# A change to a kernel

A Trainium2 kernel in raw Bass. Each change is traced through the code before it is run; then its result is given, and at the end why.

## The inputs

From the reference program:

~~~python
D_MODEL = 2048
BATCH = 1
SEQ = 256
DEPTH = 1
DEC_BATCH = 8
DEC_SEQ = 8
PAST_LEN = 1024
PAGE_SIZE = 128
ATT_HEADS = 8
HEAD_DIM = 128
ATT_W = ATT_HEADS * HEAD_DIM
SSM_W = D_MODEL - ATT_W
SSM_GROUP = 16
SSM_GROUPS = SSM_W // SSM_GROUP
SSM_STATE = 64
D_FF = 5632
CONV_W = 3
Q_BLOCK = 128
N_MOD = 6
IN_COLS = 3 * ATT_W + SSM_W + 2 * D_MODEL
DN_ALPHA = (2.0 * DEPTH) ** 0.25
DN_BETA = (8.0 * DEPTH) ** -0.25
LN_EPS = 1e-5
SB_BIAS_LO = -7.0
SB_BIAS_HI = -5.0
kernel_name = 'stick_breaking_s5_hybrid_step'
~~~

The reference program's inputs, by name, type and shape:

~~~text
x_prompt: float32 [1, 256, 2048]
x_sample: float32 [8, 8, 2048]
cache_k: float32 [1, 80, 128, 8, 128]
cache_v: float32 [1, 80, 128, 8, 128]
state_ssm_re: float32 [1, 8, 64, 64]
state_ssm_im: float32 [1, 8, 64, 64]
state_conv: float32 [1, 8, 2, 11264]
page_table: int32 [8, 8]
c_prompt: float32 [1, 2048]
c_sample: float32 [8, 2048]
w_ada: float32 [1, 2048, 12288]
b_ada: float32 [1, 12288]
w_in: float32 [1, 2048, 8192]
w_att_br: float32 [1, 1024, 2048]
w_ssm_br: float32 [1, 1024, 2048]
w_out: float32 [1, 2048, 2048]
sb_bias: float32 [1, 8]
ssm_a_re: float32 [1, 64, 64]
ssm_a_im: float32 [1, 64, 64]
ssm_log_dt: float32 [1, 64]
ssm_b_re: float32 [1, 64, 64, 16]
ssm_b_im: float32 [1, 64, 64, 16]
ssm_c_re: float32 [1, 64, 16, 64]
ssm_c_im: float32 [1, 64, 16, 64]
ssm_d: float32 [1, 1024]
w_glu: float32 [1, 1024, 1024]
b_glu: float32 [1, 1024]
ln1_g: float32 [1, 2048]
ln1_b: float32 [1, 2048]
w_up: float32 [1, 2048, 11264]
conv_w: float32 [1, 3, 11264]
conv_b: float32 [1, 11264]
w_down: float32 [1, 5632, 2048]
ln2_g: float32 [1, 2048]
ln2_b: float32 [1, 2048]
~~~

## The kernel

This version passes the check below. Parts that the changes do not touch are left out, as marked.

~~~python
import math
import concourse.bass as bass
from concourse import mybir
P = 128
F32 = mybir.dt.float32
F32R = mybir.dt.float32r
I32 = mybir.dt.int32
ALU = mybir.AluOpType
ACT = mybir.ActivationFunctionType
ds = bass.ds
D = 2048
NP = 256
SB, ST = 8, 8
T = NP + SB * ST
HEADS, HD = 8, 128
AW = HEADS * HD
SW = D - AW
GROUPS, GC, GS = 64, 16, 64
FF = 5632
PAGE, PAGES = 128, 8
KD = D // P
KA = AW // P
JF = FF // P
MODS = 6
NC = 1 + SB
CHUNK = 8
CP = NP // CHUNK
CT = CP + SB
GB = P // GC
BATCHES = GROUPS // GB
# ... lines 31 to 40 left out
RING = 4
# ... lines 42 to 44 left out
class Own:
    def __init__(self, eng, sem):
        self.eng, self.sem, self.count, self.index = eng, sem, 0, None
    def begin(self, index, per_pass, first=0):
        self.index, self.per_pass, self.k, self.first = index, per_pass, 0, first
    def end(self, passes):
        assert self.k == self.per_pass, (self.k, self.per_pass)
        self.count, self.index = self.count + passes * self.per_pass, None
    def mark(self, instruction):
        instruction.then_inc(self.sem, 1)
        if self.index is None:
            self.count += 1
        else:
            self.k += 1
    def settle(self):
        at = self.count if self.index is None else self.index * self.per_pass + (self.count - self.first * self.per_pass + self.k)
        self.eng.wait_ge(self.sem, at)
    def step(self, instruction):
        self.mark(instruction)
        self.settle()
def hybrid_step(nc, x_prompt, x_sample, cache_k, cache_v, state_ssm_re, state_ssm_im, state_conv, page_table,
# ... lines 66 to 71 left out
    S = {}
    def sem(name):
        S[name] = nc.alloc_semaphore(name)
        return S[name]
    base = (nc.sbuf_base + 127) // 128 * 128
    def at(name, shape, offset, dtype=F32):
        return nc.alloc_sbuf_tensor_at(name, shape, dtype, offset=base + offset)
    CH = T * 4
    small, r_x, r_h = 0, 16384, 16384 + KD * CH
    r_ring = r_h + 2 * KD * CH
    r_split = r_ring + RING * KD * P * 4
    r_u = r_split + 4 * KD * P * 4
    r_q, r_k, r_v = r_u + KA * CH, r_u + 2 * KA * CH, r_u + 3 * KA * CH
    r_vtok = r_v + KA * CH
    r_attl = r_vtok + 3 * AW * 4
    r_tail = r_attl + KA * CH
    mod = at("mod", [P, MODS * KD, NC], small)
    par = at("par", [P, 256], small + 3456)
    cw = at("cw", [P, 3 * 2 * JF + KA], small + 4480)
    ident = at("ident", [P, P], small + 5568)
# ... lines 92 to 101 left out
    xT = at("xT", [P, KD, T], r_x)
    hH, hL = (at(n, [P, KD, T], r_h + i * KD * CH, F32R) for i, n in enumerate(("hH", "hL")))
    ring = [at(f"ring{i}", [P, KD, P], r_ring + i * KD * P * 4) for i in range(RING)]
    wH = [at(f"wH{i}", [P, KD, P], r_split + 2 * i * KD * P * 4, F32R) for i in range(2)]
    wL = [at(f"wL{i}", [P, KD, P], r_split + (2 * i + 1) * KD * P * 4, F32R) for i in range(2)]
    pring = [at(f"pring{i}", [P, KD, P], r_vtok + i * KD * P * 4) for i in range(2)]
    projT = at("projT", [P, 4 * KA, T], r_u)
# ... lines 109 to 135 stand in the diff
    vpage = [at(f"vpage{i}", [P, AW], r_ring + i * 4096) for i in range(PAGES)]
    kpage = [at(f"kpage{i}", [P, AW], o) for i, o in enumerate((r_split, r_split + 4096, r_vtok + 2 * AW * 4))]
    kTp = [at(f"kTp{i}", [P, HEADS, PAGE], r_split + 8192 + i * 4096) for i in range(2)]
    HQ = HEADS * ST
    sz, se, sS, sR = (at(n, [P, PAGES + 1, HQ], r_split + 16384 + i * 2304) for i, n in enumerate(("sz", "se", "sS", "sR")))
    pz, pe_, pS = (at(n, [P, 384], r_split + 25600 + i * 1536) for i, n in enumerate(("pz", "pe_", "pS")))
# ... lines 142 to 180 left out
    gate = [at(f"gate{i}", [P, T], r_tail + i * CH) for i in range(4)]
# ... lines 182 to 197 left out
    bank = [nc.alloc_psum_tensor(f"bank{i}", [P, 512], F32) for i in range(8)]
    u_tok = nc.dram_tensor("u_tok", (T, SW), F32).ap()
    y_tok = nc.dram_tensor("y_tok", (T, SW), F32).ap()
    w1_d = nc.dram_tensor("w1_d", (BATCHES, P, GB * P), F32).ap()
    p_d = nc.dram_tensor("p_d", (BATCHES, P, GB * P), F32).ap()
    gates_d = nc.dram_tensor("gates_d", (2 * KD, P, T), F32).ap()
    taps_d = nc.dram_tensor("taps_d", (P + 112, SW), F32).ap()
# ... lines 205 to 218 left out
    gate_stored, gate_landed = ([sem(f"{n}{i}") for i in range(4)] for n in ("gate_stored", "gate_landed"))
    pring_landed = [sem(f"pring_landed{i}") for i in range(2)]
    uraw_landed, w1_landed, kt_landed, pt_landed, y_stored = ([sem(f"{n}{i}") for i in range(2)] for n in (
        "uraw_landed", "w1_landed", "kt_landed", "pt_landed", "y_stored"))
    kpage_landed = [sem(f"kpage_landed{i}") for i in range(KSLOTS)]
# ... lines 224 to 230 stand in the diff
              ("out", OUT, KD // 4, [KD] * 4)]
    def nth_pair(n):
        return n // 2
    def nth_round(n):
        return (n - GLU) // RING
# ... lines 236 to 257 left out
    def alone(eng):
        eng.sem_inc(S["carried"], 1)
# ... lines 260 to 268 left out
    def samples(ap):
        return ap[:, NP:T].rearrange("p (b t) -> p b t", b=SB)
    def late(t):
        return t[:, NP + 2:EXT].rearrange("p (b t) -> p b t", b=SB)[:, :, 0:ST]
    def per_sample(ap):
        return ap.unsqueeze(2).to_broadcast([P, SB, ST])
# ... lines 275 to 291 left out
    def proj_turns():
        for first, dst in ((0, stage), (3 * KA, vtok), (2 * KA, kstage)):
            for half in range(2):
                for t in range(3):
                    rows = min(P, T - t * P)
# ... lines 297 to 304 left out
        for first in (0, 4, 8):
# ... lines 306 to 308 left out
        for first in range(0, SB * 2, 4):
            yield ([(conv_raw[:, first + r, :], 2 * JF) for r in range(4)], P, conv_st[:, first:first + 4, :])
    def rows_out_turns():
        for first in range(0, NC * 2, 4):
            n = min(4, NC * 2 - first)
            yield [(rows_out[:, first + r, :], P) for r in range(n)], 2 * JF, rows_t[:, first:first + n, :]
    def y_turns():
        for quarter in range(4):
            for t in range(3):
                rows = min(P, T - t * P)
# ... lines 319 to 321 left out
        return sum(w for _, w in sources)
    rows_copied = []
    block = nc.Block()
    with block:
        @block.sync
        def _(sp):
            sp.dma_start(crows[0:1, :], c_prompt).then_inc(S["c_landed"], 16)
            sp.dma_start(crows[1:NC, :], c_sample).then_inc(S["c_landed"], 16)
# ... lines 330 to 333 left out
            def load_unit(n, s, block_no, unit):
                sp.wait_ge(S["unit_done"], n + 1)
                alone(sp)
                sp.dma_start(wide(ring[s]), w_ada_d[unit][:, :, ds(block_no * BLOCK, BLOCK)]).then_inc(unit_landed[s], 16)
            def load_proj(n, s, column):
                sp.wait_ge(S["split_done"], n + (1 + RING - 2))
                alone(sp)
                sp.dma_start(pring[s][:], w_in_d[:, :, ds(column, P)]).then_inc(pring_landed[s], 16)
            lp = S["params_landed"]
            for a, b in ((0, b_ada), (96, ln1_g), (112, ln1_b)):
                n = b.shape[1] // P
                sp.dma_start(pr[a:a + n, 0, :], b[0].rearrange("(r c) -> r c", c=P)).then_inc(lp, 16)
            for a, b in ((0, conv_b), (88, ln2_g), (104, ln2_b), (120, b_glu)):
                n = b.shape[1] // P
# ... lines 348 to 370 stand in the diff
            ck = cache_k[0].rearrange("n t h d -> n t (h d)")
            cv = cache_v[0].rearrange("n t h d -> n t (h d)")
            vs = v_sample[0].rearrange("b t h d -> b t (h d)")
# ... lines 374 to 399 left out
            sp.wait_ge(S["w1_stored"], 16 * BATCHES)
# ... lines 401 to 408 left out
            def load_weights(b, e):
                sp.wait_ge(S["g_done"], b + 1)
                sp.dma_start(W1[e][:], w1_d[ds(b, 1)].rearrange("o p (g m) -> (o p) g m", m=P)).then_inc(w1_landed[e], 16)
# ... lines 412 to 419 left out
            sp.wait_ge(S["g_done"], BATCHES + 2)
            sp.wait_ge(S["taps_stored"], 16 * BATCHES)
            sp.wait_ge(S["p_stored"], 16 * BATCHES)
            def load_out(b, e):
                sp.wait_ge(S["y_done"], b + 1)
                for s in range(CHUNK):
                    a = (CHUNK - 1 - s) * GC
                    sp.dma_start(Kt[e][:, s, :], taps_d[a:a + P, ds(b * P, P)]).then_inc(kt_landed[e], 16)
                sp.dma_start(Pt[e][:], p_d[ds(b, 1)].rearrange("o p (g m) -> (o p) g m", m=P)).then_inc(pt_landed[e], 16)
# ... lines 429 to 434 left out
            for e in range(2):
                sp.wait_ge(y_stored[e], 8 * BATCHES)
            yt = y_tok[0:NP].rearrange("(t p) d -> p t d", p=P)
            sp.dma_start(ytk[:, 0:2, :], yt).then_inc(S["ytk_landed"], 16)
            sp.dma_start(ytk[0:SB * ST, 2, :], y_tok[NP:T]).then_inc(S["ytk_landed"], 16)
            sp.wait_ge(S["y_pre"], KA)
# ... lines 441 to 443 left out
            with sp.Fori(0, KD // 2) as i:
                for cc in range(4):
# ... lines 446 to 448 left out
                    sp.dma_start(gate[cc][:], gates_d[ds(i * 2 + (cc // 2 + cc % 2 * KD), 1)].rearrange("o p t -> (o p) t")).then_inc(gate_landed[cc], 16)
# ... lines 450 to 455 left out
            for q, nj in enumerate(QUARTERS):
                n0 = first_of[f"up{q}"]
                with sp.Fori(0, nj // 2) as i:
                    for cc in range(4):
                        column = (j0 + cc // 2) * P + (cc % 2) * FF
# ... lines 461 to 466 left out
            sp.wait_ge(S["flips_read"], 60)
# ... lines 468 to 470 left out
            for n in range(4):
                sp.wait_ge(S["flips_read"], 63 + 3 * n)
                c = slice(n * 512, n * 512 + 512)
                sp.dma_start(y_prompt[0].rearrange("(t p) d -> p t d", p=P)[:, :, c], ytok[:, 0:2, c]).then_inc(S["y_out"], 16)
                sp.dma_start(y_sample.rearrange("b t d -> (b t) d")[:, c], ytok[0:SB * ST, 2, c]).then_inc(S["y_out"], 16)
# ... lines 476 to 478 left out
        def _(pool):
# ... lines 480 to 499 left out
            own.mark(g.affine_select(out=mn, in_=mn, compare_op=ALU.is_gt, fill=-1.0, base=0,
                                     pattern=[[0, HEADS], [1, ST]], channel_multiplier=-1))
            own.step(g.affine_select(out=sign[:, 0:1], in_=sign[:, 0:1], compare_op=ALU.is_gt, fill=-1.0, base=GS,
# ... lines 503 to 509 stand in the diff
                    return t[:, gs, 1:CHUNK + 1].unsqueeze(3).to_broadcast([P, GB, CHUNK, GC])
                def rows(t):
                    return t[:, gs, :].unsqueeze(2).to_broadcast([P, GB, CHUNK, GC])
# ... lines 513 to 533 stand in the diff
            own.mark(g.memset(sR[:], 0.0))
            own.mark(g.memset(sz[:], 0.0))
            own.mark(g.memset(se[:], 0.0))
            own.mark(g.memset(q_cols[:], 0.0))
            own.mark(g.tensor_tensor(o_sel[:], ident[:, 0:HQ], ident[:, HQ:2 * HQ], ALU.add))
# ... lines 539 to 544 left out
            def store_rows(prompt, sample, src, name):
                pool.dma_start(prompt.rearrange("(t p) c -> p t c", p=P), src[:, 0:2, :]).then_inc(S[name], 16)
                pool.dma_start(sample, src[0:SB * ST, 2, :]).then_inc(S[name], 16)
            pool.wait_ge(S["flips_read"], f + 6)
            store_rows(u_tok[0:NP], u_tok[NP:T], stage, "u_stored")
            pool.wait_ge(S["flips_read"], f + 12)
            store_rows(v_prompt[0, 0].rearrange("t h d -> t (h d)"), v_sample[0].rearrange("b t h d -> (b t) (h d)"), vtok, "v_stored")
            pool.wait_ge(S["flips_read"], f + 18)
            store_rows(k_prompt[0, 0].rearrange("t h d -> t (h d)"), k_sample[0].rearrange("b t h d -> (b t) (h d)"), kstage, "k_stored")
            def attend(i, front=True, back=True):
                j = i - 1
                if back:
# ... lines 557 to 560 left out
                    g.tensor_copy(k_new[:], projT[:, 2 * KA:3 * KA, ds(j * ST + NP, ST)]).then_inc(S["k_staged"], 1)
                if front:
                    pool.wait_ge(S["scored"], i * (PAGES // 2) + 1)
                    g.tensor_copy(q_cols[:, :, 0:ST], projT[:, KA:2 * KA, ds(i * ST + NP, ST)]).then_inc(S["q_staged"], 1)
                if back:
# ... lines 566 to 568 left out
                    for p in range(PAGES - 2, -1, -1):
                        ins = g.tensor_tensor(sR[:, p, :], sR[:, p + 1, :], sS[:, p + 1, :], ALU.add)
                        if p:
                            own.step(ins)
                        else:
                            ins.then_inc(S["s_r"], 1)
# ... lines 575 to 632 left out
            for q, nj in enumerate(QUARTERS):
                with pool.Fori(0, nj // 2) as i:
                    own.begin(i, 8)
                    for cc in range(4):
                        block_no = i * 2 + (j0 + cc // 2 + (cc % 2) * JF)
# ... lines 638 to 641 left out
                        g.tensor_copy(tail[:, :, 0:2], conv_st[:, :, ds(block_no, 1)].rearrange("p (b i) o -> p b (i o)", b=SB)).then_inc(S["halo"], 1)
# ... lines 643 to 656 left out
            for e in range(2):
                pool.wait_ge(y_stored[e], 8 * BATCHES)
        @block.tensor
        def _(pe):
            t = nc.tensor
            turned = [0]
            def turn(turns, ready=None):
                for n, (sources, rows, _) in enumerate(turns):
                    if ready and n in ready:
                        ready[n]()
                    if turned[0] >= 4:
                        pe.wait_ge(S["flips_read"], turned[0] - 3)
                    b, c = bank[4 + turned[0] % 4], 0
                    for src, w in sources:
                        k = src.shape[0]
                        last = t.transpose(b[0:rows, c:c + w], src, ident[0:k, 0:k])
                        c += w
                    last.then_inc(S["flipped"], 1)
                    turned[0] += 1
            pe.sem_inc(S["ada_turned"], 1)
# ... lines 677 to 684 left out
            setup = list(setup_turns())
            turn(setup[:1], {0: lambda: pe.wait_ge(S["silu_ready"], 1)})
            def ada_unit(s, landed, block_no, unit):
                pe.wait_ge(unit_landed[s], landed)
                if unit == 0:
                    pe.wait_ge(S["ada_copied"], block_no + 1)
                    alone(pe)
                for k in range(UNITS):
                    last = t.matmul(bank[2][k * QUAD:(k + 1) * QUAD, :], c_cols[:, unit * UNITS + k, :], wide(ring[s])[:, k, :],
                                    start=(unit == 0), stop=(unit == UNITS - 1))
                last.then_inc(S["unit_done"], 1)
            def ada_turn(block_no):
                pe.wait_ge(S["ada_copied"], block_no + 2)
                pe.wait_ge(S["ada_mod"], block_no + 1)
# ... lines 699 to 728 stand in the diff
                acc = bank[cc % 2][:, 0:T]
                a, b = wH[cc % 2], wL[cc % 2]
                for k in range(K):
                    if ready:
                        pe.wait_ge(ready[0], ready[1] + k + 1)
                    t.matmul(acc, a[:, k, :], high[:, k, :], start=(k == 0), stop=False)
                    t.matmul(acc, a[:, k, :], low[:, k, :], start=False, stop=False)
                    last = t.matmul(acc, b[:, k, :], high[:, k, :], start=False, stop=(k == K - 1))
# ... lines 737 to 747 stand in the diff
            pe.wait_ge(S["consts_ready"], 1)
            pe.wait_ge(S["flips_read"], turned[0])
            q_flat = q_cols[:].rearrange("p h c -> p (h c)")
            flip_banks = ((0, 1), (2, 6))
            def attend(i, front=True, back=True):
# ... lines 753 to 781 left out
                def head_scores():
# ... lines 783 to 791 left out
                    t.matmul(bank[4][:, NP:NP + P], kh[:, P:NP], q[:, P:NP], start=True, stop=True).then_inc(S["pz_done"], 1)
                def sums():
# ... lines 794 to 798 left out
                    t.matmul(bank[4][:, P:NP], ones[:], pS[:, NP:NP + P], start=False, stop=True).then_inc(S["p_cs"], 1)
# ... lines 800 to 802 left out
                def outputs():
# ... lines 804 to 806 left out
                    t.matmul(bank[4][:, P:NP], vh[:, 1, :], pe_[:, NP:NP + P], start=False, stop=True).then_inc(S["p_pv"], 1)
# ... lines 808 to 896 left out
            pe.wait_ge(S["flips_read"], turned[0])
            with pe.Fori(0, BATCHES // 2) as i:
                for e in range(2):
                    b = i * 2 + e
                    pe.wait_ge(S["us_ready"], b + 1)
                    pe.wait_ge(kt_landed[e], i * (16 * CHUNK) + 16 * CHUNK)
# ... lines 903 to 909 left out
            pe.wait_ge(S["y_read"], BATCHES + 2)
            pe.wait_ge(S["ytk_landed"], 32)
            for c in range(KA):
                if c >= 4:
                    pe.wait_ge(S["y_pre"], c - 3)
                for tt in range(3):
                    rows = min(P, T - tt * P)
                    last = t.transpose(bank[4 + c % 4][:, tt * P:tt * P + rows], ytk[0:rows, tt, c * P:(c + 1) * P], ident[0:rows, 0:rows])
                last.then_inc(S["ytk_turned"], 1)
            pe.wait_ge(S["y_ready"], KA)
            passes(pe, "glu", None, 0, lambda i, _: [products(i, GLU, cc, KA, ygH, ygL) for cc in range(4)])
            pe.wait_ge(S["s_ready"], KA)
# ... lines 922 to 924 left out
            def layer_norm(nth):
                for k in range(KD):
                    pe.wait_ge(S["x_pre"], KD * nth + k + 2)
                    last = t.matmul(bank[2][:, 0:T], mean_of[:], xT[:, k, :], start=(k == 0), stop=(k == KD - 1))
                last.then_inc(S["mean_done"], 1)
                for k in range(KD):
                    pe.wait_ge(S["squared"], KD * nth + k + 1)
# ... lines 932 to 947 left out
            turn(y_turns(), {3 * n: lambda n=n: pe.wait_ge(S["normed"], 4 * (n + 1)) for n in range(4)})
        @block.scalar
        def _(act):
# ... lines 951 to 954 left out
            act.sem_inc(S["w_read"], 1)
# ... lines 956 to 958 left out
                act.sem_inc(s, 1)
            act.wait_ge(S["c_landed"], 32)
            a.activation(csil[:], crows[:], ACT.Sigmoid).then_inc(S["prep_act"], 1)
# ... lines 962 to 974 stand in the diff
                a.activation(wH[cc % 2][:, 0:K, :], ring[cc][:, 0:K, :], ACT.Copy).then_inc(S["hi_done"], 1)
            def split_proj(n, e, landed):
                act.wait_ge(pring_landed[e], landed)
                act.wait_ge(S["chunk_done"], n + 1)
                a.activation(wH[e][:], pring[e][:], ACT.Copy).then_inc(S["hi_done"], 1)
# ... lines 980 to 990 left out
            def copy_rows(n, block_no):
                act.wait_ge(S["unit_done"], n + (1 + RING))
                act.wait_ge(S["ada_turned"], block_no + 1)
                a.activation(ada_rows[:], bank[2][:], ACT.Copy).then_inc(S["ada_copied"], 1)
            def ada_pass(i):
                copy_rows(i * UNITS + UNITS - 1, i)
            with act.Fori(0, 2) as i:
                ada_pass(i)
# ... lines 999 to 1030 stand in the diff
                        copy_rows(i * UNITS + (UNITS1 + m), i + 2 * UNITS)
                    act.wait_ge(S["chunk_done"], i * 4 + (m + 3))
                    if gates:
                        if not first:
# ... lines 1035 to 1050 stand in the diff
                def read_page(p):
                    act.wait_ge(S["k_flipped"], i * PAGES + (p + KSLOTS + 1))
                    act.wait_ge(S["scored"], i * (PAGES // 2) + (p // 2 + 1))
                    a.activation(kTp[p % 2][:, 4:8, :].rearrange("p h k -> p (h k)"), bank[1 if p % 2 == 0 else 6][:], ACT.Copy).then_inc(S["kt_act"], 1)
                def copy_scores():
                    act.wait_ge(S["scored"], j * (PAGES // 2) + 5)
                    act.wait_ge(S["z_turned"], j + 1)
                    a.activation(z_rows[:], bank[7][:], ACT.Copy).then_inc(S["z_copied"], 1)
# ... lines 1059 to 1070 left out
                def copy_outputs():
                    act.wait_ge(S["pv_rows"], j + 2)
                    a.activation(o_rows[:], bank[5][:], ACT.Copy).then_inc(S["o_act"], 1)
# ... lines 1074 to 1099 left out
            with act.Fori(0, BATCHES) as i:
                act.wait_ge(S["ug_flipped"], i + 3)
                a.activation(U[:, ds(i * GB, GB), :].rearrange("p g c -> p (g c)"), bank[4][:, 0:GB * CT], ACT.Copy).then_inc(S["u_ready"], 1)
# ... lines 1103 to 1146 left out
            for k in range(KD + 1):
                if k < KD:
                    gain(k, 0, 96, 112, S["gained"])
                if k >= 1:
                    act.wait_ge(S["modulated"], k)
                    a.activation(hH[:, k - 1, :], res[(k - 1) % 2][:], ACT.Copy).then_inc(S["h2_hi"], 1)
            conv = 0
            for q, nj in enumerate(QUARTERS):
                n0 = first_of[f"up{q}"]
                def up_pass(i, next_ks, n0=n0, conv=conv, q=q):
                    for cc in range(4):
# ... lines 1158 to 1160 left out
                        a.activation(ext[cc][:, 2:2 + NP], b[:, 0:NP], ACT.Copy).then_inc(S["conv_ev"], 1)
                        tail = ext[cc][:, NP + 2:EXT].rearrange("p (b t) -> p b t", b=SB)
                        a.activation(tail[:, :, 2:2 + ST], samples(b), ACT.Copy).then_inc(acc_free[cc % 2], 1)
# ... lines 1164 to 1176 left out
        def _(dve):
# ... lines 1178 to 1186 left out
            MUL, ADD, SUB = ALU.mult, ALU.add, ALU.subtract
            flips = [0]
            def read_turns(turns):
                for sources, rows, dst in turns:
                    dve.wait_ge(S["flipped"], flips[0] + 1)
                    src = bank[4 + flips[0] % 4][0:rows, 0:width(sources)]
                    if len(dst.shape) == 3:
                        src = src.rearrange("p (a b) -> p a b", a=dst.shape[1])
                    v.tensor_copy(dst, src).then_inc(S["flips_read"], 1)
                    flips[0] += 1
            dve.wait_ge(S["prep_act"], 1)
            v.tensor_tensor(csil[:], csil[:], crows[:], MUL).then_inc(S["silu_ready"], 1)
            setup = list(setup_turns())
# ... lines 1200 to 1205 left out
            dve.wait_ge(S["flips_read"], 1)
            dve.sem_inc(S["c_ready"], 1)
            def split_low(n, cc, K):
                dve.wait_ge(S["hi_done"], n + 1)
                v.tensor_tensor(wL[cc % 2][:, 0:K, :], ring[cc][:, 0:K, :], wH[cc % 2][:, 0:K, :].bitcast(F32), SUB)\
                    .then_inc(S["split_done"], 1)
# ... lines 1212 to 1236 stand in the diff
            def exponential(out, x):
                step(v.tensor_scalar(kk, x, 1.0 / math.log(2.0), None, MUL))
                step(v.tensor_scalar(kk, kk, ROUND, None, ADD))
                step(v.tensor_scalar(kk, kk, ROUND, None, SUB))
# ... lines 1241 to 1302 left out
            def over_n(z):
                return z.unsqueeze(2).to_broadcast([P, GROUPS, GC])
            own.mark(v.tensor_tensor(bb1[:], b1[:], over_n(fr), MUL))
            step(v.tensor_tensor(bt[:], b2[:], over_n(fi), MUL))
            step(v.tensor_tensor(bb1[:], bb1[:], bt[:], ADD))
            own.mark(v.tensor_tensor(bb2[:], b2[:], over_n(fr), MUL))
# ... lines 1309 to 1350 stand in the diff
                    split_low(i * 4 + (n0 + c), c, own_ks[c])
                elif next_ks:
                    split_low(i * 4 + (n0 + c), c - 4, next_ks[c - 4])
            def start_stream(n0, ks):
# ... lines 1355 to 1366 stand in the diff
            dve.wait_ge(S["ada_mod"], 1 + MODS * UNITS)
            own.mark(v.tensor_scalar(mod[:, G1:G1 + KD, :], mod[:, G1:G1 + KD, :], 1.0, None, ADD))
            own.step(v.tensor_scalar(mod[:, SC2:, :], mod[:, SC2:, :], 1.0, None, ADD))
            f = flips[0]
            for m in range(4):
                dve.wait_ge(gate_stored[m], 16 * (2 * KD // 4))
# ... lines 1373 to 1377 left out
            def attend(i, front=True, back=True):
# ... lines 1379 to 1410 left out
                def head_output():
# ... lines 1412 to 1414 left out
                    v.tensor_tensor(attL[:, ds(j, 1), 0:NP], o, attH[:, ds(j, 1), 0:NP].bitcast(F32), SUB).then_inc(S["att_p"], 1)
                def sample_output():
# ... lines 1417 to 1420 left out
                    v.tensor_tensor(attL[:, :, cols], o, attH[:, :, cols].bitcast(F32), SUB).then_inc(S["att_s"], 1)
# ... lines 1422 to 1560 left out
            def residual(src, m, gain, ready, free=None, r=res[0]):
                col = mod[:, ds(m + gain, 1), :].rearrange("p o c -> p (o c)")
                own.mark(v.tensor_scalar(r[:, 0:NP], src[:, 0:NP], col[:, 0:1], None, MUL))
                ins = v.tensor_tensor(samples(r[:]), samples(src), per_sample(col[:, 1:NC]), MUL)
# ... lines 1565 to 1595 left out
            for k in range(KD + 1):
                if k < KD:
                    dve.wait_ge(S["gained"], k + 1)
                    tmp = res[k % 2]
                    own.mark(v.tensor_scalar(tmp[:, 0:NP], xT[:, k, 0:NP], mod[:, SC2 + k, 0:1], mod[:, SH2 + k, 0:1], MUL, ADD))
                    own.step(v.tensor_tensor(samples(tmp), samples(xT[:, k, :]), per_sample(mod[:, SC2 + k, 1:NC]), MUL))
                    v.tensor_tensor(samples(tmp), samples(tmp), per_sample(mod[:, SH2 + k, 1:NC]), ADD).then_inc(S["modulated"], 1)
# ... lines 1603 to 1608 left out
            for q, nj in enumerate(QUARTERS):
# ... lines 1610 to 1637 left out
                def down_pass(i, next_ks):
                    for cc in range(4):
# ... lines 1640 to 1642 left out
                        ins = v.tensor_tensor(y, y, acc, ADD) if q else v.tensor_copy(y, acc)
# ... lines 1644 to 1676 left out
~~~

## The check

Each version is built for the chip and then run in the instruction-level simulator with its race detector on. The run must end, and the outputs must be finite and agree with the reference within bounds. A version can fail by a data race, a semaphore race, a deadlock, NaN or inf, wrong values, a read of memory that it has not written, or a refusal by the build. The simulator fills memory that was never written with NaN and refuses most reads of bytes that still belong to an earlier tile. The race detector takes semaphore waits and drains, with what follows from them, as order. Queue order serves between TensorE's matmuls and transposes, except in the row-tile case below; on another engine it does not order a compute instruction's write after an earlier compute instruction's read, whatever the distance. It also counts as data races, when nothing orders them, two engines on one PSUM bank and 32-partition quadrant, reads included; two matmuls from different row tiles of one tiling mode into one bank and quadrant; and two Pool instructions in which different Q7 cores both read or both write the same 16 partitions, the cores being counted from each operand's start partition. A wait on an engine's compute instruction covers its earlier compute instructions. Most reads of SBUF or PSUM bytes last written under another tensor's name are refused, padding included.

## Change 1, to the kernel above

~~~diff
--- before.py
+++ after.py
@@ -109,27 +109,30 @@
     xrows = at("xrows", [P, 3, D], r_h)
     crows = at("crows", [NC, D], r_h + 24576)
     csil = at("csil", [NC, D], r_h + 32768)
-    b_raw = at("b_raw", [GROUPS, 3, GS * GC], r_u + 8704)
-    c_raw = at("c_raw", [GROUPS, GC, 3, GS], r_u + 8704 + 12288)
-    zeros = at("zeros", [112, AW], r_u + 8704 + 24576 + 512)
-    r_tail2 = r_vtok + 16384
-    pr = at("pr", [P, 2, P], r_tail2)
-    prw = at("prw", [2 * JF, 3, P], r_tail2 + 1024)
-    prd = at("prd", [KA, P], r_tail2 + 2560)
-    a_raw = at("a_raw", [GROUPS, 2, P], r_tail2 + 3072)
-    log_dt = at("log_dt", [P, GROUPS], r_tail2 + 4096)
-    small64 = at("small64", [P, 20, GROUPS], r_tail2 + 4352)
-    two_n = at("two_n", [P, GROUPS], r_tail2 + 4352 + 5120 + 576, I32)
+    r_more = r_vtok + 2 * KD * P * 4
+    b_raw = at("b_raw", [GROUPS, 3, GS * GC], r_split)
+    c_raw = at("c_raw", [GROUPS, GC, 3, GS], r_split + 12288)
+    b1, b2 = (at(n, [P, GROUPS, GC], r_split + 24576 + i * 4096) for i, n in enumerate(("b1", "b2")))
+    r_prep = r_u + 6656
+    V, VT, PT, PX, w1s = (at(n, [P, GB, P], r_prep + i * 4096) for i, n in enumerate(("V", "VT", "PT", "PX", "w1s")))
+    o_s = at("o_s", [P, P], r_prep + 20480)
+    bb1, bb2, c2 = (at(n, [P, GROUPS, GC], r_prep + 20992 + i * 4096) for i, n in enumerate(("bb1", "bb2", "c2")))
+    c1 = at("c1", [P, GROUPS, GC], r_more + 2048)
+    bt = at("bt", [P, GROUPS, GC], r_prep)
+    zeros = at("zeros", [112, AW], r_prep + 8192)
+    small64 = at("small64", [P, 20, GROUPS], r_prep + 12288)
+    pr = at("pr", [P, 2, P], r_prep + 17408)
+    prw = at("prw", [2 * JF, 3, P], r_prep + 18432)
+    prd = at("prd", [KA, P], r_prep + 19968)
+    a_raw = at("a_raw", [GROUPS, 2, P], r_tail + 2 * CH)
+    log_dt = at("log_dt", [P, GROUPS], r_tail + 2 * CH + 1024)
+    two_n = at("two_n", [P, GROUPS], r_tail + 2 * CH + 1280, I32)
+    modulated = [at(f"modulated{i}", [P, T], r_tail + i * CH) for i in range(2)]
     c_cols = at("c_cols", [P, KD, QUAD], r_small2)
     ada_rows = at("ada_rows", [P, BLOCK], r_small2 + 2048)
     add_up = at("add_up", [P, NC], r_small2 + 4096)
     pows = [at(f"pow{n}", [P, GROUPS, CHUNK + 1], r_u + i * 2304) for i, n in enumerate(("R", "I"))]
-    revs = [at(f"rev{n}", [P, GROUPS, CHUNK], r_u + 4608 + i * 2048) for i, n in enumerate(("R", "I"))]
-    b1, b2, c1, c2 = (at(n, [P, GROUPS, GC], r_vtok + i * 4096) for i, n in enumerate(("b1", "b2", "c1", "c2")))
-    bb1, bb2, bt = (at(n, [P, GROUPS, GC], r_h + 24576 + i * 4096) for i, n in enumerate(("bb1", "bb2", "bt")))
-    V, VT, PT, PX, P_, w1s = (at(n, [P, GB, P], r_u + 8704 + i * 4096)
-                              for i, n in enumerate(("V", "VT", "PT", "PX", "Pm", "w1s")))
-    o_s = at("o_s", [P, P], r_u + 8704 + 6 * 4096)
+    revs = [at(f"rev{n}", [P, GROUPS, CHUNK], o) for n, o in (("R", r_u + 4608), ("I", r_more))]
     vtok = at("vtok", [P, 3, AW], r_vtok)
     stage = at("stage", [P, 3, AW], r_attl)
     kstage = at("kstage", [P, 3, AW], r_ring)
@@ -224,7 +227,7 @@
     vpage_landed = [sem(f"vpage_landed{i}") for i in range(PAGES)]
     acc_free = [sem(f"acc_free{i}") for i in range(2)]
     UNITS = D // BLOCK
-    PROJ, GATES, GLU = 0, 4 * KA, 4 * KA + 2 * KD
+    GATES, PROJ, GLU = 0, 2 * KD, 4 * KA + 2 * KD
     MERGE, OUT = GLU + KA, GLU + KA + 2 * KD
     FFN = OUT + KD
     stages = [("glu", GLU, KA // 4, [KA] * 4), ("merge", MERGE, KD // 2, [KA] * 4),
@@ -348,23 +351,25 @@
                 sp.dma_start(pr[a:a + n, 1, :], b[0].rearrange("(r c) -> r c", c=P)).then_inc(lp, 16)
             sp.dma_start(prw[:], conv_w[0].rearrange("i (r c) -> r i c", c=P)).then_inc(lp, 16)
             sp.dma_start(prd[:], ssm_d[0].rearrange("(r c) -> r c", c=P)).then_inc(lp, 16)
-            with sp.Fori(0, 2 * UNITS) as i:
+            def load_block(n, block_no):
                 for u in range(UNITS):
-                    load_unit(i * UNITS + u, u, i, u)
-            def proj_pass(i, column, first=False):
+                    load_unit(n * UNITS + u, u, block_no, u)
+            def column(n):
+                n = n - PROJ
+                return n * P + (3 * AW if n < KA else -AW) if n >= 0 else 4 * AW + (n + PROJ) * P
+            with sp.Fori(0, UNITS - 1) as i:
+                for half in range(2):
+                    load_block(i * 2 + half, i + half * UNITS)
+            load_block(2 * UNITS - 2, UNITS - 1)
+            load_proj(0, 0, column(0))
+            load_proj(1, 1, column(1))
+            load_block(2 * UNITS - 1, 2 * UNITS - 1)
+            for i in range(GLU // 4):
                 for m in range(4):
                     load_unit(i * UNITS + (UNITS1 + m), m, i + 2 * UNITS, m)
-                    if first and m == 0:
-                        sp.wait_ge(S["p_stored"], 16 * BATCHES)
-                        sp.wait_ge(S["w_flipped"], 1 + BATCHES)
-                    load_proj(i * 4 + (PROJ + m), m % 2, column + m * P)
-            proj_pass(0, 3 * AW, first=True)
-            with sp.Fori(1, 2) as i:
-                proj_pass(i, i * (4 * P) + 3 * AW)
-            with sp.Fori(2, 8) as i:
-                proj_pass(i, i * (4 * P) - 2 * 4 * P)
-            with sp.Fori(8, 16) as i:
-                proj_pass(i, i * (4 * P))
+                    n = i * 4 + m + 2
+                    if n < GLU:
+                        load_proj(n, m % 2, column(n))
             sp.dma_start(pages[:], page_table.rearrange("b n -> (b n)").unsqueeze(0)).then_inc(S["pages_landed"], 16)
             sp.wait_ge(S["pages_landed"], 16)
             sp.wait_ge(S["chunk_done"], 2 + GLU)
@@ -503,7 +508,19 @@
                                      pattern=[[0, 1]], channel_multiplier=-1))
             g.tensor_scalar(sign[:, 1:2], sign[:, 0:1], -1.0, None, ALU.mult).then_inc(S["consts_ready"], 1)
             pool.dma_start(taps_d[P:P + 112], zeros[:]).then_inc(S["zeros_stored"], 16)
+            pool.wait_ge(S["zeros_stored"], 16)
             pool.wait_ge(S["prep_dve"], 1)
+            def state_weights(i):
+                gs = ds(i * GB, GB)
+                def blocks(z):
+                    return z[:].rearrange("p g (s n) -> p g s n", n=GC)
+                pool.wait_ge(S["w_flipped"], i + 1)
+                for z, power, rows in ((V, revs[0], bb1), (VT, revs[1], bb2)):
+                    own.mark(g.tensor_tensor(blocks(z), power[:, gs, :].unsqueeze(3).to_broadcast([P, GB, CHUNK, GC]),
+                                             rows[:, gs, :].unsqueeze(2).to_broadcast([P, GB, CHUNK, GC]), ALU.mult))
+                own.settle()
+                g.tensor_tensor(V[:], V[:], VT[:], ALU.add).then_inc(S["v_ready"], 1)
+                pool.wait_ge(S["v_ready"], i + 1)
             def out_of_state(i, first=False):
                 gs = ds(i * GB, GB)
                 def power(t):
@@ -513,21 +530,25 @@
                 def blocks(t):
                     return t[:].rearrange("p g (s n) -> p g s n", n=GC)
                 own.mark(g.tensor_tensor(blocks(PT), power(pows[0]), rows(c1), ALU.mult))
-                own.step(g.tensor_tensor(blocks(PX), power(pows[1]), rows(c2), ALU.mult))
                 if not first:
                     pool.wait_ge(S["p_stored"], i * 16)
-                own.step(g.tensor_tensor(P_[:], PT[:], PX[:], ALU.add))
-                pool.dma_start(p_d[ds(i, 1)].rearrange("o p c -> (o p) c"), P_[:].rearrange("p g m -> p (g m)")).then_inc(S["p_stored"], 16)
-            out_of_state(0, first=True)
-            with pool.Fori(1, BATCHES) as i:
-                own.begin(i, 3, first=1)
-                out_of_state(i)
-                own.end(BATCHES - 1)
-            with pool.Fori(GATES // 4, GLU // 4) as i:
+                own.step(g.tensor_tensor(blocks(PX), power(pows[1]), rows(c2), ALU.mult))
+                own.step(g.tensor_tensor(PX[:], PT[:], PX[:], ALU.add))
+                pool.dma_start(p_d[ds(i, 1)].rearrange("o p c -> (o p) c"), PX[:].rearrange("p g m -> p (g m)")).then_inc(S["p_stored"], 16)
+            def store_gates(i):
                 for m in range(4):
                     pool.wait_ge(acc_free[m % 2], i * 2 + (m // 2 + 2))
                     alone(pool)
-                    pool.dma_start(gates_d[ds(i * 4 + (m - GATES), 1)].rearrange("o p t -> (o p) t"), gate[m][:]).then_inc(gate_stored[m], 16)
+                    pool.dma_start(gates_d[ds(i * 4 + m, 1)].rearrange("o p t -> (o p) t"), gate[m][:]).then_inc(gate_stored[m], 16)
+            state_weights(0)
+            out_of_state(0, first=True)
+            with pool.Fori(1, BATCHES) as i:
+                own.begin(i, 5, first=1)
+                store_gates(i - 1)
+                state_weights(i)
+                out_of_state(i)
+                own.end(BATCHES - 1)
+            store_gates(BATCHES - 1)
             for m in range(4):
                 pool.wait_ge(gate_stored[m], 16 * (2 * KD // 4))
             pool.wait_ge(S["chunk_done"], 2 + GLU)
@@ -699,30 +720,30 @@
                 for c in range(BLOCK // P):
                     last = t.matmul(bank[3][:, c * NC:(c + 1) * NC], ada_rows[:, c * P:(c + 1) * P], add_up[:], start=True, stop=True)
                 last.then_inc(S["ada_turned"], 1)
+            def ada_block(n):
+                for u in range(UNITS):
+                    ada_unit(u, n * 16 + 16, n, u)
+                ada_turn(n)
             pe.wait_ge(S["c_ready"], 1)
-            for u in range(UNITS):
-                ada_unit(u, 16, 0, u)
-            ada_turn(0)
-            turn(setup[1:12], {0: lambda: pe.wait_ge(S["params_landed"], 9 * 16), 2: lambda: pe.wait_ge(S["ssm_landed"], 11 * 16)})
-            with pe.Fori(1, UNITS) as i:
-                for u in range(UNITS):
-                    ada_unit(u, i * 16 + 16, i, u)
-                ada_turn(i)
-            turn(setup[12:], {0: lambda: pe.wait_ge(S["x_landed"], 32)})
-            with pe.Fori(UNITS, 2 * UNITS) as i:
-                for u in range(UNITS):
-                    ada_unit(u, i * 16 + 16, i, u)
-                    if u % 2:
-                        b = i * 2 + (u // 2 - 2 * UNITS)
-                        pe.wait_ge(S["v_ready"], b + 1)
-                        pe.wait_ge(S["w_read"], b + 1)
-                        for gg in range(GB):
-                            t.transpose(bank[4 + gg // 4][:, (gg % 4) * P:(gg % 4 + 1) * P], V[:, gg, :], ident[:])
-                        for gg in range(GB):
-                            last = t.matmul(bank[6][:, gg * GC:(gg + 1) * GC], V[:, gg, :],
-                                            c1[:, ds(b * GB + gg, 1), :].rearrange("p o n -> p (o n)"), start=True, stop=True)
-                        last.then_inc(S["w_flipped"], 1)
-                ada_turn(i)
+            ada_block(0)
+            turn(setup[1:4], {0: lambda: pe.wait_ge(S["params_landed"], 9 * 16), 2: lambda: pe.wait_ge(S["ssm_landed"], 5 * 16)})
+            ada_block(1)
+            turn(setup[12:20], {0: lambda: pe.wait_ge(S["x_landed"], 32)})
+            ada_block(2)
+            turn(setup[20:28])
+            ada_block(3)
+            turn(setup[4:12], {0: lambda: pe.wait_ge(S["ssm_landed"], 11 * 16)})
+            for n in range(4, 2 * UNITS):
+                ada_block(n)
+            def state_weights(b):
+                pe.wait_ge(S["v_ready"], b + 1)
+                pe.wait_ge(S["w_read"], b + 1)
+                for gg in range(GB):
+                    t.transpose(bank[4 + gg // 4][:, (gg % 4) * P:(gg % 4 + 1) * P], V[:, gg, :], ident[:])
+                for gg in range(GB):
+                    last = t.matmul(bank[6][:, gg * GC:(gg + 1) * GC], V[:, gg, :],
+                                    c1[:, ds(b * GB + gg, 1), :].rearrange("p o n -> p (o n)"), start=True, stop=True)
+                last.then_inc(S["w_flipped"], 1)
             def product(n, cc, K, half_n, high, low, ready=None):
                 pe.wait_ge(S["split_done"], n + (1 + RING))
                 pe.wait_ge(acc_free[cc % 2], half_n + 1)
@@ -737,11 +758,17 @@
                 last.then_inc(S["chunk_done"], 1)
             def products(i, n0, cc, K, high, low, ready=None):
                 product(i * 4 + (n0 + cc), cc, K, i * 2 + (nth_pair(n0) + cc // 2), high, low, ready)
-            with pe.Fori(0, GLU // 4) as i:
+            def proj_pass(i, gates):
                 for m in range(4):
                     ada_unit(m, i * 16 + (UNITS1 // RING * 16 + 16), i + 2 * UNITS, m)
                     product(i * 4 + m, m, KD, i * 2 + m // 2, hH, hL, (S["h_ready"], 0) if m == 0 else None)
+                    if gates and m == 2:
+                        state_weights(i)
                 ada_turn(i + 2 * UNITS)
+            with pe.Fori(GATES // 4, PROJ // 4) as i:
+                proj_pass(i, True)
+            with pe.Fori(PROJ // 4, GLU // 4) as i:
+                proj_pass(i, False)
             for a_ in acc_free:
                 pe.wait_ge(a_, nth_pair(GLU) + 1)
             turn(proj_turns())
@@ -962,13 +989,14 @@
             for v in range(2):
                 act.dma_start(a_raw[:, 0, v * GS:(v + 1) * GS], ssm_a_re[0]).then_inc(S["ssm_landed"], 16)
                 act.dma_start(a_raw[:, 1, v * GS:(v + 1) * GS], ssm_a_im[0]).then_inc(S["ssm_landed"], 16)
+            act.dma_start(log_dt[:], ssm_log_dt.to_broadcast([P, GROUPS])).then_inc(S["ssm_landed"], 16)
+            act.dma_start(xrows[:, 0:2, :], x_prompt[0].rearrange("(t p) d -> p t d", p=P)).then_inc(S["x_landed"], 16)
+            act.dma_start(xrows[0:SB * ST, 2, :], x_sample.rearrange("b t d -> (b t) d")).then_inc(S["x_landed"], 16)
+            act.wait_ge(S["ssm_landed"], 5 * 16)
             for v, (b, c) in enumerate(((ssm_b_re, ssm_c_re), (ssm_b_im, ssm_c_im), (ssm_b_re, ssm_c_re))):
                 act.dma_start(b_raw[:, v, :], b[0].rearrange("g p n -> g (p n)")).then_inc(S["ssm_landed"], 16)
                 act.dma_start(c_raw[:, :, v, :], c[0]).then_inc(S["ssm_landed"], 16)
-            act.dma_start(log_dt[:], ssm_log_dt.to_broadcast([P, GROUPS])).then_inc(S["ssm_landed"], 16)
             act.dma_start(bias_h[:], sb_bias.to_broadcast([P, HEADS])).then_inc(S["bias_landed"], 16)
-            act.dma_start(xrows[:, 0:2, :], x_prompt[0].rearrange("(t p) d -> p t d", p=P)).then_inc(S["x_landed"], 16)
-            act.dma_start(xrows[0:SB * ST, 2, :], x_sample.rearrange("b t d -> (b t) d")).then_inc(S["x_landed"], 16)
             def split_high(n, cc, K, n4):
                 act.wait_ge(ring_landed[cc], n4 * 16 + 16)
                 act.wait_ge(S["chunk_done"], n + 1)
@@ -999,32 +1027,24 @@
             act.wait_ge(S["angle_ready"], 1)
             a.activation(small64[:, 6, :], small64[:, 4, :], ACT.Sin).then_inc(S["prep_act"], 1)
             a.activation(small64[:, 7, :], small64[:, 4, :], ACT.Sin, scale=0.5).then_inc(S["prep_act"], 1)
-            with act.Fori(2, UNITS) as i:
+            with act.Fori(2, 2 * UNITS - 1) as i:
                 ada_pass(i)
-            def ssm_pass(i, first=False):
-                for u in (1, 3):
-                    if u == UNITS - 1:
-                        copy_rows(i * UNITS + u, i)
-                    b = i * 2 + (u // 2 - 2 * UNITS)
-                    act.wait_ge(S["w_flipped"], b + 2)
-                    if not (first and u == 1):
-                        act.wait_ge(S["w1_stored"], b * 16)
-                        act.wait_ge(S["taps_stored"], b * 16)
-                    a.activation(w1s[:, 0:4, :].rearrange("p g m -> p (g m)"), bank[4][:], ACT.Copy)
-                    a.activation(w1s[:, 4:8, :].rearrange("p g m -> p (g m)"), bank[5][:], ACT.Copy)
-                    a.activation(o_s[:], bank[6][:, 0:P], ACT.Copy).then_inc(S["w_read"], 1)
-                    act.wait_ge(S["w_read"], b + 2)
-                    alone(act)
-                    act.dma_start(w1_d[ds(b, 1)].rearrange("o p c -> (o p) c"), w1s[:].rearrange("p g m -> p (g m)")).then_inc(S["w1_stored"], 16)
-                    act.dma_start(taps_d[0:P, ds(b * P, P)], o_s[:]).then_inc(S["taps_stored"], 16)
-            ssm_pass(UNITS, first=True)
-            with act.Fori(UNITS + 1, 2 * UNITS) as i:
-                ssm_pass(i)
-            for name in ("w1_stored", "taps_stored", "p_stored"):
-                act.wait_ge(S[name], 16 * BATCHES)
-            act.wait_ge(S["zeros_stored"], 16)
+            ada_pass(2 * UNITS - 1)
+            def state_weights(b, first=False):
+                act.wait_ge(S["w_flipped"], b + 2)
+                if not first:
+                    act.wait_ge(S["w1_stored"], b * 16)
+                    act.wait_ge(S["taps_stored"], b * 16)
+                a.activation(w1s[:, 0:4, :].rearrange("p g m -> p (g m)"), bank[4][:], ACT.Copy)
+                a.activation(w1s[:, 4:8, :].rearrange("p g m -> p (g m)"), bank[5][:], ACT.Copy)
+                a.activation(o_s[:], bank[6][:, 0:P], ACT.Copy).then_inc(S["w_read"], 1)
+                act.wait_ge(S["w_read"], b + 2)
+                alone(act)
+                act.dma_start(w1_d[ds(b, 1)].rearrange("o p c -> (o p) c"), w1s[:].rearrange("p g m -> p (g m)")).then_inc(S["w1_stored"], 16)
+                act.dma_start(taps_d[0:P, ds(b * P, P)], o_s[:]).then_inc(S["taps_stored"], 16)
+            act.wait_ge(S["prep_dve"], 1)
             for e in range(2):
-                split_proj(PROJ + e, e, 16)
+                split_proj(e, e, 16)
             def proj_pass(i, gates, first=False, last=False):
                 for m in range(4):
                     if m == UNITS - 1:
@@ -1035,16 +1055,20 @@
                             act.wait_ge(gate_stored[m], i * 16 - GATES // 4 * 16)
                         a.activation(gate[m][:], bank[m % 2][:, 0:T], ACT.Sigmoid).then_inc(acc_free[m % 2], 1)
                     else:
-                        a.activation(projT[:, ds(i * 4 + m, 1), :].rearrange("p o t -> p (o t)"),
+                        a.activation(projT[:, ds(i * 4 + (m - PROJ), 1), :].rearrange("p o t -> p (o t)"),
                                      bank[m % 2][:, 0:T], ACT.Copy).then_inc(acc_free[m % 2], 1)
                     if not (last and m >= 2):
                         split_proj(i * 4 + (m + 2), m % 2, i * 32 + (m // 2 + 1) * 16 + 16)
-            with act.Fori(0, GATES // 4) as i:
+                    if gates and m == 2:
+                        state_weights(i, first)
+            proj_pass(GATES // 4, True, first=True)
+            with act.Fori(GATES // 4 + 1, PROJ // 4) as i:
+                proj_pass(i, True)
+            for name in ("w1_stored", "taps_stored", "p_stored"):
+                act.wait_ge(S[name], 16 * BATCHES)
+            with act.Fori(PROJ // 4, GLU // 4 - 1) as i:
                 proj_pass(i, False)
-            proj_pass(GATES // 4, True, first=True)
-            with act.Fori(GATES // 4 + 1, GLU // 4 - 1) as i:
-                proj_pass(i, True)
-            proj_pass(GLU // 4 - 1, True, last=True)
+            proj_pass(GLU // 4 - 1, False, last=True)
             act.wait_ge(S["flips_read"], 4 + 8 + KD + 18)
             def attend(i, front=True, back=True):
                 j = i - 1
@@ -1212,25 +1236,51 @@
             def split_proj(n, e):
                 dve.wait_ge(S["hi_done"], n + 1)
                 v.tensor_tensor(wL[e][:], pring[e][:], wH[e][:].bitcast(F32), SUB).then_inc(S["split_done"], 1)
-            def ada_out(b):
-                dve.wait_ge(S["ada_turned"], b + 2)
+            def ada_out(nth, b):
+                dve.wait_ge(S["ada_turned"], nth + 2)
                 n = BLOCK // P
                 v.tensor_tensor(mod[:, ds(b * n, n), :], bank[3][:, 0:n * NC].rearrange("p (m c) -> p m c", c=NC),
                                 par[:, ds(b * n, n)].unsqueeze(2).to_broadcast([P, n, NC]), ADD).then_inc(S["ada_mod"], 1)
-            pieces = [lambda b=b: ada_out(b) for b in range(UNITS)]
-            def piece(count=1):
-                for _ in range(min(count, len(pieces))):
-                    pieces.pop(0)()
-            read_turns(setup[1:12])
-            piece()
+            def modulate(k, shift, scale, high, low, ready, tmp):
+                own.mark(v.tensor_scalar(tmp[:, 0:NP], xT[:, k, 0:NP], mod[:, scale + k, 0:1], mod[:, shift + k, 0:1], MUL, ADD))
+                own.step(v.tensor_tensor(samples(tmp), samples(xT[:, k, :]), per_sample(mod[:, scale + k, 1:NC]), MUL))
+                own.step(v.tensor_tensor(samples(tmp), samples(tmp), per_sample(mod[:, shift + k, 1:NC]), ADD))
+                own.step(v.tensor_copy(high[:, k, :], tmp))
+                v.tensor_tensor(low[:, k, :], tmp, high[:, k, :].bitcast(F32), SUB).then_inc(ready, 1)
+            SH1, SC1, G1, SH2, SC2, G2 = (m * KD for m in range(MODS))
+            def block(n):
+                ada_out(n, n // 2 + n % 2 * UNITS)
+            def tiles(q):
+                first = q * (KD // UNITS)
+                dve.wait_ge(S["ada_mod"], 2 * q + 3)
+                dve.wait_ge(S["flips_read"], flips[0])
+                own.step(v.tensor_scalar(mod[:, SC1 + first:SC1 + first + KD // UNITS, :], mod[:, SC1 + first:SC1 + first + KD // UNITS, :], 1.0, None, ADD))
+                for k in range(first, first + KD // UNITS):
+                    modulate(k, SH1, SC1, hH, hL, S["h_ready"], modulated[k % 2][:])
+            def with_block(n):
+                block(n)
+                if n == 1:
+                    read_turns(setup[12:20])
+                if n == 2:
+                    read_turns(setup[20:28])
+                    tiles(0)
+                if n == 3:
+                    read_turns(setup[4:12])
+                    dve.wait_ge(S["flips_read"], flips[0])
+                    tiles(1)
+                if n == 5:
+                    tiles(2)
+            pieces = {20: 1, 40: 2, 60: 3, 74: 4, 84: 5}
+            block(0)
+            read_turns(setup[1:4])
             dve.wait_ge(S["flips_read"], flips[0])
             steps = [0]
             def step(ins):
                 own.mark(ins)
+                own.settle()
                 steps[0] += 1
-                if steps[0] % 20 == 0:
-                    piece()
-                own.settle()
+                if steps[0] in pieces:
+                    with_block(pieces.pop(steps[0]))
             def s64(n):
                 return small64[:, n, :]
             aR, aI, dt, expo, ang, mag, sn, shf, kk, rden, lb1, t0, t1_, fr, fi = (s64(n) for n in range(15))
@@ -1309,42 +1359,10 @@
             step(v.tensor_tensor(bt[:], b1[:], over_n(fi), MUL))
             v.tensor_tensor(bb2[:], bb2[:], bt[:], SUB).then_inc(S["prep_dve"], 1)
             dve.wait_ge(S["prep_dve"], 1)
-            piece(len(pieces))
-            read_turns(setup[12:])
-            def state_weights(b):
-                gs = ds(b * GB, GB)
-                def blocks(z):
-                    return z[:].rearrange("p g (s n) -> p g s n", n=GC)
-                dve.wait_ge(S["w_flipped"], b + 1)
-                for z, power, rows in ((V, revs[0], bb1), (VT, revs[1], bb2)):
-                    ins = v.tensor_tensor(blocks(z), power[:, gs, :].unsqueeze(3).to_broadcast([P, GB, CHUNK, GC]),
-                                          rows[:, gs, :].unsqueeze(2).to_broadcast([P, GB, CHUNK, GC]), MUL)
-                    own.mark(ins)
-                own.settle()
-                v.tensor_tensor(V[:], V[:], VT[:], ADD).then_inc(S["v_ready"], 1)
-                dve.wait_ge(S["v_ready"], b + 1)
-            def ssm_pass(i, last=False):
-                state_weights(i * 2 + (1 - 2 * UNITS))
-                if not last:
-                    state_weights(i * 2 + (2 - 2 * UNITS))
-                ada_out(i)
-            state_weights(0)
-            with dve.Fori(UNITS, 2 * UNITS - 1) as i:
-                own.begin(i, 4, first=UNITS)
-                ssm_pass(i)
-                own.end(UNITS - 1)
-            ssm_pass(2 * UNITS - 1, last=True)
-            def modulate(k, shift, scale, high, low, ready, tmp):
-                own.mark(v.tensor_scalar(tmp[:, 0:NP], xT[:, k, 0:NP], mod[:, scale + k, 0:1], mod[:, shift + k, 0:1], MUL, ADD))
-                own.step(v.tensor_tensor(samples(tmp), samples(xT[:, k, :]), per_sample(mod[:, scale + k, 1:NC]), MUL))
-                own.step(v.tensor_tensor(samples(tmp), samples(tmp), per_sample(mod[:, shift + k, 1:NC]), ADD))
-                own.step(v.tensor_copy(high[:, k, :], tmp))
-                v.tensor_tensor(low[:, k, :], tmp, high[:, k, :].bitcast(F32), SUB).then_inc(ready, 1)
-            SH1, SC1, G1, SH2, SC2, G2 = (m * KD for m in range(MODS))
-            dve.wait_ge(S["ada_mod"], 1 + 2 * UNITS)
-            own.step(v.tensor_scalar(mod[:, SC1:SC1 + KD, :], mod[:, SC1:SC1 + KD, :], 1.0, None, ADD))
-            for k in range(KD):
-                modulate(k, SH1, SC1, hH, hL, S["h_ready"], small64[:].rearrange("p a b -> p (a b)")[:, (k % 2) * T:(k % 2 + 1) * T])
+            assert not pieces
+            block(6)
+            block(7)
+            tiles(3)
             def split_ahead(i, n0, cc, next_ks, own_ks):
                 c = cc + 2
                 if c < 4:
@@ -1355,12 +1373,12 @@
                 for c in range(2):
                     split_low(n0 + c, c, ks[c])
             for e in range(2):
-                split_proj(PROJ + e, e)
+                split_proj(e, e)
             def proj_pass(i, last=False):
                 for m in range(4):
                     if not (last and m >= 2):
                         split_proj(i * 4 + (m + 2), m % 2)
-                ada_out(i + 2 * UNITS)
+                ada_out(i + 2 * UNITS, i + 2 * UNITS)
             with dve.Fori(0, GLU // 4 - 1) as i:
                 proj_pass(i)
             proj_pass(GLU // 4 - 1, last=True)
~~~

### Trace

1. The diff, hunk by hunk.
- Layout: `b_raw`, `c_raw`, `b1`, `b2` go to `r_split`; the state buffers go to `r_prep`; `revI` and `c1` go to `r_more`; `a_raw`, `log_dt`, `two_n`, `modulated` go to `r_tail`.
- `GATES, PROJ` become 0 and 32.
- SP: new block order, `column(n)`, new load loops; the waits on `p_stored` and `w_flipped` go.
- Pool: takes `state_weights`, drops `P_`, adds `store_gates` and a wait on `zeros_stored`.
- PE: `ada_block`, setup turns reordered, `state_weights` in the gate passes on banks 4 to 6.
- ACT: x loads moved up, a wait at 80 on `ssm_landed`, `state_weights` in the gate passes, `projT` index less `PROJ`.
- DVE: `ada_out(nth, b)`, `block`, `tiles`, `pieces`; `block(0)` stands before `read_turns(setup[1:4])`.

2. Layout. `CH` = 1280, `r_h` = 36864, `r_ring` = 77824, `r_split` = 110592, `r_u` = 143360, `r_vtok` = 184320, `r_tail` = 206848. `b_raw` ends at 122880, `c_raw` at 135168, `b2` at 143360. `r_prep` = 150016, exactly where `revR` ends. V to `w1s` end at 170496, `o_s` at 171008, `c2` at 183296. `pring` is 184320 to 200704, `revI` ends at 202752, `c1` at 206848. `two_n` ends at 210944, inside the gate area that ends at 211968. Buffers live at the same time do not overlap.

3. Do the aliases inside `r_prep` have order? `zeros` lies on `PT`; Pool waits `zeros_stored` at 16 first. `bt` lies on `V` and `small64` on `PX`; Pool waits `prep_dve`, raised by the last DVE preparation operation. `wH` lies on `b_raw`; ACT waits `prep_dve` before `split_proj(e, e, 16)`. `projT` covers all of it from pass 8 on; ACT first waits `w1_stored`, `taps_stored` and `p_stored` at 128, and had waited `w_flipped` at 9 for the last batch. These close.

4. Pool counting. `own.begin(i, 5, first=1)`: marks are V, VT, PT, PX and the sum, five in all. For i = 1 the offset is what the peeled trip left, and `own.end(7)` adds 35. `V` is rewritten only after `w_flipped` at i + 1, which follows PE's reads. `PX` is rewritten after `p_stored` at i*16. Nothing is missing here.

5. SP columns. n = 0 gives 4*1024; n = 31 gives 4096 + 3968 = 8064, the last block of 8192. n = 32 becomes 0, giving 3072; n = 40 becomes 8, giving 1024 - 1024 = 0; n = 63 gives 3968 - 1024 = 2944. `load_proj` runs two ahead, n < 64. Block order on SP is 0, 4, 1, 5, 2, 6, 3, 7, matching `n // 2 + n % 2 * UNITS` on DVE.

6. Turn order. PE turns `setup[1:4]`, `[12:20]`, `[20:28]`, `[4:12]`; DVE reads the same order around blocks 1, 2, 3. With `setup[0]` the total is 28 = 4 + 8 + KD, the constant used by ACT. `tiles(0)` waits `ada_mod` at 3, blocks 0 and 1, which are mod blocks 0 and 4: the shift and scale of k = 0 to 3. `tiles(3)` waits 9, all eight. `tiles` writes `hH` over `xrows` only after `flips_read` has all x turns. The order holds.

7. Could the gate passes lock? Pass i on PE needs `v_ready` at i + 1, from Pool's `state_weights(i)`, which follows `store_gates(i - 1)`. That needs the accumulators of pass i - 1, which ACT frees. ACT's `gate[m]` write in pass i waits `gate_stored` at i*16, from the same stores. No cycle appears.

8. The moved `block(0)`. It calls `ada_out(0, 0)`: `dve.wait_ge(S["ada_turned"], nth + 2)`, then adds `bank[3]` and `par[:, ds(b * n, n)]` into `mod`. With n = 4 it reads `par[:, 0:4]`. Who writes `par` before this? SP loads `b_ada` to rows 0 to 95 of `pr[:, 0, :]`, with `params_landed`. PE's first wait on `params_landed` at 9*16 is the ready hook of turn 0 in `turn(setup[1:4], ...)`, after `ada_block(0)`. `par` has 256 columns, the two halves of `pr` transposed, and its copy out of PSUM is made by `read_turns(setup[1:4])`.

9. Can an earlier turn have filled it? The list inside `setup_turns` is left out, but PE runs only `setup[:1]` first, on `silu_ready`, which concerns `csil`; nothing waits for the parameters before turn 1. DVE's one earlier turn is closed by `flips_read` at 1. The removed text had `read_turns(setup[1:12])` ahead of `piece()`, so `par` was filled first. The new text has `block(0)` and then `read_turns(setup[1:4])`. The `ada_turned` wait at 2 covers `bank[3]` and says nothing about `par`.

10. Followed as the machine goes: PE finishes `ada_turn(0)`, `ada_turned` reaches 2, and DVE reads `par[:, 0:4]` with nothing ever written there. The simulator's fill is NaN, so `mod[:, 0:4, :]` would become NaN and reach `hH` through `tiles(0)`. No timing helps, because the only writer stands later on the same engine. The later copy into `par` also has no wait after this read; PE's `setup[1]` transposes need no `ada_mod` from block 0. The Trainium skill's Vector page says the pipeline flush between operations is not a data-visibility fence, and the check does not take DVE queue order for a write after a read. That race is met only at the second access.

11. Weighing. Steps 2 to 7 found the new aliases and counts covered. Step 8's read of `par` before its first write is certain on every schedule and comes at the first modulation block. The NaN it spreads and the unordered overwrite are later consequences. The forecast is a failure by a read of memory never written, with NaN or the race as the other ways it might be reported.

Verdict before the run: it reads memory that it has not written, or goes out of bounds (chance of passing: 6 in 100).

### Result

The version read memory that it had not written, or went out of bounds.

~~~text
RuntimeError: Attempt to read data for sbuf tensor par_50 (id: 7) accessed memory that's uninitialized
~~~

## Trying a fix

Steps 8 to 10 found it: `par_50` in the message is `par`, read by `block(0)` before `read_turns(setup[1:4])` writes it. The repair puts that read after those copies and their `flips_read` wait, since three turns give no later completion to lean on.

~~~diff
--- before.py
+++ after.py
@@ -1272,7 +1272,7 @@
                     tiles(2)
             pieces = {20: 1, 40: 2, 60: 3, 74: 4, 84: 5}
-            block(0)
             read_turns(setup[1:4])
             dve.wait_ge(S["flips_read"], flips[0])
+            block(0)
             steps = [0]
             def step(ins):
~~~

The wait on `flips_read` now covers the copies into `par` before `ada_out(0, 0)` reads it. PE's turns 1 to 3 need no `ada_mod`, and `ada_turn(1)` still gets its count of 2 from block 0, so no cycle appears. No count or byte moves. The remaining risk is a fault in the many new aliases or in left-out lines that the early stop hid. Chance of passing: 80 in 100.

The patched version passed the check.

The pass confirms that the order and the wait suffice in the simulator; the patched version was not run on a chip. The patch cures the fault. That `read_turns(setup[1:4])` writes `par` rests on the left-out `setup_turns`, which the pass bears out. It only puts block 0's add after the three setup turns; the new block order and the rest of the change stay. No run with change 1 in it had the copies first without the `flips_read` wait between them and the add.

## Why change 1 failed

The rule, never read what has not been written, comes from the stated check. Before the change, `read_turns(setup[1:12])` stood ahead of `piece()`, and PE's later turns waited for `flips_read` of earlier copies. A chip would be harmed too (not run): the code shows block 0, the shift of the first four tiles, taking leftover SBUF bytes in place of the bias, and `tiles(0)` carrying them into `hH`.

The trace in hindsight. Steps 8 and 9 decided it, and they hold. Both rest partly on the left-out body of `setup_turns`; the message confirms that the operand was unwritten at that read. Step 6 also leans on that body for which turns carry x, and the patched version supports it. Step 10's NaN reaching `hH` is not run, since the simulator stopped at the read. Its second fault, the copy with no wait after the read, is likewise not run, and the patched version does not have it: there the copies come first. The pass also supports, for the simulator, the layouts and counts of steps 2 to 7.

To carry over. When a change moves a consumer ahead of other work, on its own engine or on another, check each operand of the consumer for its first writer: a wait that covers one operand, here `bank[3]`, need not cover another, here `par`.
